# A change to a kernel

A Trainium2 kernel in raw Bass. Each change is traced through the code before it is run; then its result is given, and at the end why.

## The inputs

From the reference program:

~~~python
D_MODEL = 1024
BATCH = 1
SEQ = 256
DEPTH = 2
MLSTM_INNER = 2 * D_MODEL
MLSTM_HEADS = 4
MLSTM_HEAD_DIM = MLSTM_INNER // MLSTM_HEADS
MLSTM_CONV = 4
QKV_BLOCK = 4
MLSTM_CHUNK = 128
S5_GROUP = 16
S5_GROUPS = D_MODEL // S5_GROUP
S5_STATE = 64
S5_CHUNK = 128
DT_MIN = 0.001
DT_MAX = 0.1
D_FF = 2816
N_EXPERTS = 8
TOP_K = 2
N_EVEN = (DEPTH + 1) // 2
N_ODD = DEPTH // 2
DEEPNORM_ALPHA = (2 * DEPTH) ** 0.25
DEEPNORM_BETA = (8 * DEPTH) ** -0.25
LN_EPS = 1e-5
GRID_W = 64
CTX_LEN = 256
N_MIXERS = 3
EPS = 1e-6
ROPE_BASE = 10000.0
Q_BLOCK = 128
N_MOD = 6
MLA_HEADS = 8
MLA_NOPE = 128
MLA_ROPE = 64
MLA_V = 128
MLA_Q_RANK = 384
MLA_KV_RANK = 256
HG_HEADS = 8
HG_DK = D_MODEL // HG_HEADS
HG_DV = D_MODEL // HG_HEADS
HG_CHUNK = 64
DF_HEADS = 8
DF_DQK = D_MODEL // (2 * DF_HEADS)
DF_DV = 2 * DF_DQK
D_FF_2 = -(-(8 * D_MODEL) // (3 * 256)) * 256
N_MLA = (DEPTH + N_MIXERS - 1) // N_MIXERS
N_HG = (DEPTH + N_MIXERS - 2) // N_MIXERS
N_DF = DEPTH // N_MIXERS
def setup_inputs(seed=0):
    out = dict(first_inputs(seed))
    for name, value in second_inputs(seed + 1).items():
        if name != "x":
            out[name + "_2"] = value
    return out
def setup_inputs(seed=0):
    import zlib
    import numpy as np
    out = dict(_drawn_inputs(seed))
    spreads = {}
    factors = {'ada_b': 3.279,
     'ln_mix_g': 2.729,
     'ln_mix_b': 2.83,
     'ln_ffn_g': 2.924,
     'ln_ffn_b': 2.824,
     'mlstm_conv_b': 6.962,
     'mlstm_norm_w': 8.0,
     'mlstm_skip': 8.0,
     's5_lambda_re': 64.0,
     's5_lambda_im': 40.512,
     's5_b_re': 64.0,
     's5_b_im': 64.0,
     's5_c_re': 46.016,
     's5_c_im': 64.0,
     's5_log_dt': 55.424,
     's5_b_glu': 6.132,
     'norm1_w_2': 7.053,
     'norm2_w_2': 6.452,
     'mla_q_norm_w_2': 8.0,
     'mla_kv_norm_w_2': 8.0,
     'mla_qn_w_2': 8.0,
     'mla_qr_w_2': 8.0,
     'mla_kn_w_2': 8.0,
     'mla_kr_w_2': 8.0,
     'hg_o_norm_w_2': 27.082}
    for name, (base, spread) in spreads.items():
        noise = np.random.default_rng([zlib.crc32(name.encode()), seed]).standard_normal(out[name].shape)
        drawn = base * np.exp(spread * noise) if base else spread * noise
        out[name] = jnp.asarray(drawn.astype(out[name].dtype))
    for name, factor in factors.items():
        out[name] = (out[name] * factor).astype(out[name].dtype)
    return out
~~~

## The kernel

This version passes the check below. Parts that the changes do not touch are left out, as marked.

~~~python
from contextlib import ExitStack
import numpy as np
import concourse.bass as bass
from concourse import mybir
P = 128
F32 = mybir.dt.float32
ALU = mybir.AluOpType
ACT = mybir.ActivationFunctionType
AX = mybir.AxisListType
D = 1024
T = 256
DC = D // P
# ... lines 13 to 19 left out
HC = DH // P
CONV = 4
FF = 2816
FC = FF // P
FSTEPS = FC // 2
# ... lines 25 to 30 left out
AH = 8
# ... lines 32 to 34 left out
RING = 6
SLOT = 2048
# ... lines 37 to 56 left out
    put("before", np.tile((np.arange(NE)[None] < np.arange(NE)[:, None]).reshape(1, -1), (P, 1)))
# ... lines 58 to 97 left out
def expert_tiles():
    order, late = [], None
# ... lines 100 to 115 left out
for _h in range(AH):
    MLA_ITEMS += [("qn", _h, 1), ("qr", _h, 1)]
MLA_ITEMS += [("kn", _h, 1) for _h in range(AH)]
# ... lines 119 to 132 left out
def attention_sequence():
    seq = [("S", 0, k) for k in range(3)]
    for h in range(AH):
        for k in range(3):
            if h + 1 < AH:
# ... lines 138 to 141 left out
    return seq + [("O", AH - 1, 0)]
ATTN_SEQ = attention_sequence()
TILES = [("ada_a", 12), ("m_in", 16), ("ada_b", 36), ("m_out", 8), ("ffn0", 3 * FSTEPS), ("ada_c", 48), ("glu", 8),
         ("moe", 3 * FSTEPS * NE), ("mla_in", 3), ("mla_uq", 3), ("mla_ukv", 2), ("mla_o", 4),
         ("ffn2", 34), ("hg_z", 8), ("hg_q", 4), ("hg_i", 4), ("hg_g", 4), ("hg_o", 4),
         ("ffn3", 3 * FSTEPS)]
JOBS = [("params", 5), ("xT", 4), ("m_fold", 4), ("m_in", 16), ("m_qk", 16), ("m_fsel", 1),
        ("m_v", 8), ("m_cT", 1), ("m_rows", NH), ("m_head", 4 * NH),
# ... lines 150 to 156 stand in the diff
    _, cols = shape_constants()
    tile_of, job_of = reserve(TILES), reserve(JOBS)
    with ExitStack() as ctx:
        signals = {}
        def S(name):
            if name not in signals:
                signals[name] = ctx.enter_context(nc.semaphore(name))
            return signals[name]
        def sb(name, shape, scope=ctx):
            return scope.enter_context(nc.sbuf_tensor(name, shape, F32))
        loaded = [S(f"slot_loaded{i}") for i in range(RING)]
        tile_begun = S("tile_begun")
        bank_full = [S(f"bank_full{i}") for i in range(NB)]
        bank_out = [S(f"bank_out{i}") for i in range(NB)]
        psum = ctx.enter_context(nc.psum_tensor("psum", [P, 8, BANK], F32))
        ring = sb("ring", [P, RING, SLOT])
# ... lines 173 to 197 left out
        def wait_tile(pe, t, it=None, per=0):
            more = sum(n for m, n in more_loads.items() if m <= t and m % RING == t % RING)
            pe.wait_ge(loaded[t % RING], val(16 * (t // RING + 1 + more), it, 16 * (per // RING)))
# ... lines 201 to 203 left out
        def wait_full(eng, j, it=None, per=0):
            eng.wait_ge(bank_full[j % NB], val(j // NB + 1, it, per // NB))
        def full(ins, j):
            ins.then_inc(bank_full[j % NB], 1)
        def out_of(ins, j):
            ins.then_inc(bank_out[j % NB], 1)
        def wait_out(eng, j, it=None, per=0):
            eng.wait_ge(bank_out[j % NB], val(j // NB + 1, it, per // NB))
        def bank(j):
            return psum[:, j % NB, :]
# ... lines 214 to 271 left out
        act_in = sb("act_in", [P, DC, T])
# ... lines 273 to 275 left out
        work = ExitStack()
# ... lines 277 to 283 left out
        order_ = sb("order", [P, 2, P], first)
        earlier, slots = order_[:, 0], order_[:, 1]
# ... lines 286 to 306 left out
        work = ExitStack()
# ... lines 308 to 331 left out
        work = ExitStack()
# ... lines 333 to 357 left out
        T2 = 2 * T
        a2 = sb("a2", [P, DC, T2], second)
        ctxT = sb("ctxT", [P, DC, T], second)
        norm_gain = sb("norm_gain", [P, DC, 2], second)
        halves = (xT, ctxT)
        work = ExitStack()
# ... lines 364 to 392 left out
        work = ExitStack()
# ... lines 394 to 403 left out
        rms_sq_hg = x_rows.rearrange("p r t -> p (r t)").rearrange("p (c t) -> p c t", t=T2)
        N_GATE_UP = 2 * FSTEPS
        a2_flat = a2.rearrange("p c t -> p (c t)")
        hid_t2 = a2_flat[:, 0:FC // 2 * T].rearrange("p (k t) -> p k t", t=T)
        hid_t4_tail = a2_flat[:, FC // 2 * T:FC // 2 * T + 3 * T].rearrange("p (k t) -> p k t", t=T)
        def hid_t4(k):
            return act_in[:, k] if k < 8 else hid_t4_tail[:, k - 8]
        PRODUCT_AT = {1: (0, 0), 2: (0, 1), 5: (1, 0), 7: (1, 1), 3: (2, 0), 4: (2, 1), 6: (3, 0)}
        def product_bank(side, m):
            b, half = PRODUCT_AT[m]
            return psum[:, 4 * side + b, half * T:(half + 1) * T]
        def two_products(side, b):
            return psum[:, 4 * side + b].rearrange("p (m t) -> p m t", t=T)
        def weight_quarters(n):
            tile = ring[:, (tile_of["ffn2"] + n) % RING]
            if n < N_GATE_UP:
                v = tile.rearrange("p (e k f s) -> p e k f s", e=2, k=4, f=2)
                return {(f, e): v[:, e, :, f] for f in range(2) for e in range(2)}
            kp = 2 if (n - N_GATE_UP) % 6 < 5 else 1
            v = tile[:, 0:kp * 1024].rearrange("p (k e q f s) -> p k e q f s", k=kp, e=2, q=2, f=2)
            return {(f, e): v[:, :, e, :, f] for f in range(2) for e in range(2)}
        def weight_sums(n):
            w4 = w_sums[:, n % 2]
            if n < N_GATE_UP:
                return [w4[:, i].rearrange("p (k s) -> p k s", s=P) for i in range(4)]
            kp = 2 if (n - N_GATE_UP) % 6 < 5 else 1
            return [w4[:, i, 0:kp * 256].rearrange("p (k q s) -> p k q s", k=kp, q=2) for i in range(4)]
        work = ExitStack()
        lf = sb("lf", [P, 2, AH, T2], work)
        kf = sb("kf", [P, 2, AH, T2], work)
# ... lines 434 to 439 stand in the diff
        ek = ctxT
        qh, gsil = act_in, act_in
        inverse_o = small[:, 8:24]
        state = kf
        N_LEV = len(LEVELS) + 2
        def span(tensor, offset, dims):
            return bass.AP(tensor, offset, [[tensor.shape[1] * tensor.shape[2] * tensor.shape[3], P]] + dims)
        def queries(h, a, b):
            at = h * T + a * P
            return span(ework2, at, [[2 * b, P // (2 * b)], [AH * T + b, 2], [1, b]])
        def att_blocks(g, cross):
# ... lines 451 to 456 stand in the diff
        ffn_bufs["ffn3"] = (hid3, sil3)
        def lo_half(x, b):
            return x.rearrange("p h (n t) -> p h n t", t=2 * b)[:, :, :, 0:b]
        def hi_half(x, b):
            return x.rearrange("p h (n t) -> p h n t", t=2 * b)[:, :, :, b:2 * b]
        out_tok = ework2.rearrange("p k h t -> p (k h t)")[:, 0:2 * D].rearrange("p (a d) -> p a d", a=2)
        block = ctx.enter_context(nc.Block())
        @block.sync
        def _(sp):
            def load(t, width, shape, src, it=None, per=0):
                if it is not None or t >= RING:
                    sp.wait_ge(tile_begun, val(t - RING + 2, it, per))
                dst = ring[:, t % RING, 0:width]
                for pattern, dims in shape:
                    dst = dst.rearrange(pattern, **dims)
                sp.dma_start(dst, src).then_inc(loaded[t % RING], 16)
# ... lines 473 to 487 left out
            def ffn(t0, gate, up, down, steps=FSTEPS):
                def pair(t, s, it):
                    e = s // FSTEPS if steps > FSTEPS else 0
# ... lines 491 to 535 left out
            def stage_moe():
                w13, down = w["moe_w13"][0], w["moe_w2"][0]
                def gate_up_part(t, dst, q, i, g0, n):
                    e, c = chunk_at(q, g0)
                    src = w13[e, 2 * i * P:2 * (i + 1) * P].rearrange("(k p) (u n) -> p k u n", p=P, u=2)
                    for u in range(2):
                        sp.dma_start(dst[:, :, u, g0 * P:(g0 + n) * P], src[:, :, u, c * P:(c + n) * P]
                                     ).then_inc(loaded[t % RING], 16)
                for n, (kind, q, i) in enumerate(EXPERT_TILES):
# ... lines 545 to 549 left out
                    sp.wait_ge(tile_begun, t - RING + 2)
# ... lines 551 to 584 left out
                    load_cols(tile_of["hg_z"] + i, mat, D + 256 * i, 256)
                for i in range(4):
                    load_cols(tile_of["hg_q"] + i, mat, 256 * i, 256)
                for i in range(4):
                    load_cols(tile_of["hg_i"] + i, mat, 3 * D + 256 * i, 256)
# ... lines 590 to 614 left out
        def _(pe):
            def mm_pair(t, j, src, kc=DC, start=True, stop_=True, it=None, per_t=0, per_j=0, width=256, before=None):
# ... lines 617 to 619 left out
                for n in range(2):
                    for k in range(kc):
# ... lines 622 to 626 left out
                        if n == 0 and k == 0:
                            last.then_inc(tile_begun, 1)
# ... lines 629 to 654 left out
            def ada_step(stage, s, who, n):
# ... lines 656 to 662 left out
                for k in range(DC):
# ... lines 664 to 669 left out
                    if k in (0, DC - 1):
                        last.then_inc(tile_begun, 1)
# ... lines 672 to 710 left out
            def ffn(name, steps, ready, before_last=None):
# ... lines 712 to 715 left out
                def down(t, i, last_step=False):
                    wait_tile(pe, t)
                    wait_out(pe, step_job(name, i) + 1)
                    for n in range(DC):
                        for k in range(2):
# ... lines 721 to 725 left out
                            if n == 0 and k == 0:
                                last.then_inc(tile_begun, 1)
# ... lines 728 to 763 left out
            def stage_mlstm():
# ... lines 765 to 855 left out
                for half in range(2):
                    pe.wait_ge(S("h_out_ready"), 2 * half + 2)
                    for g in range(4):
# ... lines 859 to 862 left out
                        for n in range(2):
                            for k in range(8):
# ... lines 865 to 868 left out
                                if n == 0 and k == 0:
                                    last.then_inc(tile_begun, 1)
# ... lines 871 to 875 left out
            def stage_ffn0():
# ... lines 877 to 886 left out
                ffn("ffn0", FSTEPS, lambda k: pe.wait_ge(S("ffn0_in_ready"), k + 1), turn_b_or_c)
                layer_norm(1, lambda g: pe.wait_ge(S("ln_sum_ready"), g + 1), lambda: ada_step("c", 0, 1, 2))
                ada_step("c", 1, 1, 2)
            def stage_s5():
# ... lines 891 to 929 left out
                def glu_part(i, k0, k1):
# ... lines 931 to 934 left out
                    for n in range(2):
                        for k in range(k0, k1):
# ... lines 937 to 940 left out
                            if n == 0 and k == (DC - 1 if i else 0):
                                last.then_inc(tile_begun, 1)
# ... lines 943 to 953 left out
            def stage_moe():
# ... lines 955 to 998 left out
                def few_tokens():
                    gather_tokens()
                    def gate_up(t, q, i):
                        wait_tile(pe, t)
                        tile = ring[:, t % RING].rearrange("p (k u n) -> p k u n", k=2, u=2)
                        for r in range(3):
                            for k in range(2):
                                for g in range(4):
# ... lines 1007 to 1010 left out
                                    if (r, k, g) == (0, 0, 0):
                                        last.then_inc(tile_begun, 1)
# ... lines 1013 to 1019 left out
                    def down(t, q, i):
                        wait_tile(pe, t)
                        pe.wait_ge(S("moe_hidden_turned"), q + 1)
                        for g in (2 * i, 2 * i + 1):
# ... lines 1024 to 1026 left out
                            for r in range(3):
                                for b in range(4):
# ... lines 1029 to 1032 left out
                                    if (g % 2, r, b) == (0, 0, 0):
                                        last.then_inc(tile_begun, 1)
# ... lines 1035 to 1068 left out
                def all_tokens():
# ... lines 1070 to 1084 left out
                    for n, (kind, q, i) in enumerate(EXPERT_TILES):
                        t = tile_of["moe"] + n
                        wait_tile(pe, t)
                        if kind == "gate_up":
# ... lines 1089 to 1091 left out
                            for k in range(2):
                                for u in range(2):
                                    for g in range(4):
# ... lines 1095 to 1097 left out
                                        if (k, u, g) == (0, 0, 0):
                                            last.then_inc(tile_begun, 1)
                            if i == 3:
                                last.then_inc(S("all_full"), 1)
                        else:
                            pe.wait_ge(S("all_hidden"), q + 1)
                            for k in range(2):
                                for m in range(DC):
# ... lines 1106 to 1109 left out
                                    if k == 0 and m == 0:
                                        last.then_inc(tile_begun, 1)
# ... lines 1112 to 1123 left out
            def mm_wide(j, t, col0, rows, src, kc, width, first, before=None):
                wait_free(pe, j)
                for k in range(kc):
                    if before is not None:
                        before(k)
                    at = k * width + col0
                    last = pe.matmul(bank(j)[0:rows], ring[:, t % RING, at:at + rows], src(k), start=k == 0, stop=k == kc - 1)
                    if first and k == 0:
                        last.then_inc(tile_begun, 1)
                full(last, j)
            def rms2(i, src, n=4, between=None):
# ... lines 1135 to 1142 left out
            def both_ready(i):
                def wait(k):
                    pe.wait_ge(S("a2_lat_ready"), 8 * i + k + 1)
                    pe.wait_ge(S("a2_ctx_ready"), 8 * i + k + 1)
                return wait
            def stage_mla():
# ... lines 1149 to 1194 left out
                pe.wait_ge(S("rope_ready"), AH + 1)
                for kind, h, k in ATTN_SEQ:
                    if kind == "S":
# ... lines 1198 to 1200 left out
                        spans = [(k * P, 0, T2, 0)] if k < 2 else [(T + a * P, T, T, a * T) for a in range(2)]
# ... lines 1202 to 1213 left out
                    else:
# ... lines 1215 to 1220 left out
                        for s in range(2):
                            last = pe.matmul(psum[:, HEAD_OUT, T:T2], vtok[:, 2 + s, h * P:(h + 1) * P], probTs[h % 2][:, 4 + s],
                                             start=s == 0, stop=s == 1)
                        last.then_inc(S("head_full"), 1)
                pe.wait_ge(S("head_out"), AH)
                for i in range(8):
                    t = tile_of["mla_o"] + i // 2
                    if i % 2 == 0:
                        wait_tile(pe, t)
                    mm_wide(job_of["mla_o"] + i, t, P * (i % 2), P, lambda k: oT[:, k], DC, 256, i % 2 == 0)
# ... lines 1231 to 1238 stand in the diff
                        pe.wait_ge(S("quads_out"), n - 1)
                    quarter, sums, side = weight_quarters(n), weight_sums(n), n % 2
                    operands = {1: (quarter[0, 0], lambda k: a2[:, k, 0:T]),
                                2: (quarter[0, 1], lambda k: a2[:, 4 + k, 0:T]),
                                3: (sums[3], lambda k: a2[:, 4 + k, T:T2]),
                                5: (sums[0], lambda k: x_sums[:, 0, k]),
                                6: (sums[1], lambda k: x_sums[:, 1, k]),
                                7: (sums[2], lambda k: a2[:, k, T:T2]),
                                4: (quarter[1, 1], lambda k: x_sums[:, 2, k])}
                    for m, (held, moving) in operands.items():
                        if m == 3:
                            pe.wait_ge(S("w_sums_ready"), n + 1)
# ... lines 1251 to 1256 stand in the diff
                        if m == 2:
                            last.then_inc(S("first_full"), 1)
                    last.then_inc(S("quads_full"), 1)
                def down(n):
# ... lines 1261 to 1267 stand in the diff
                                2: (quarter[0, 1], lambda g: hid2[:, 2 * g + 1, 0:T]),
                                3: (sums[3], lambda g: hid2[:, 2 * g + 1, T:T2]),
                                5: (sums[0], lambda g: hid2[:, 2 * g, T:T2]),
                                6: (sums[1], lambda g: hid_t2[:, g]),
# ... lines 1272 to 1282 stand in the diff
                            pe.wait_ge(S("hid_t_ready"), (2 if kk else 0) + (1 if m == 6 else 2))
                        held, moving = operands[m]
                        for k in range(kp):
                            last = pe.matmul(product_bank(q, m), held[:, k, q], moving(2 * kk + k),
                                             start=kk == 0 and k == 0 and m in (1, 5, 3, 6), stop=kk == 5,
                                             skip_group_check=True)
                            if at == 0 and k == 0:
                                last.then_inc(tile_begun, 1)
                        if kk == 5 and m in (2, 6, 7, 4):
                            last.then_inc(S("down_full"), 1)
                        if kk == 5 and q == 1 and m == 3 or kk < 5 and at == 13:
                            last.then_inc(S("quads_full"), 1)
                for n in range(N_GATE_UP):
                    gate_up(n)
                for n in range(N_GATE_UP, N_GATE_UP + 12):
                    down(n)
# ... lines 1299 to 1310 stand in the diff
                    t, j = tile_of["hg_i"] + i // 2, job_of["hg_i"] + i
                    if i % 2 == 0:
                        wait_tile(pe, t)
                    wait_free(pe, j)
                    for a in range(2):
                        tok = (2 * (i % 2) + a) * P
                        for k in range(DC):
                            last = pe.matmul(bank(j)[:, a * T:(a + 1) * T], a2[:, k, tok:tok + P],
                                             ring[:, t % RING, k * 256:(k + 1) * 256], start=k == 0, stop=k == DC - 1)
                            if i % 2 == 0 and a == 0 and k == 0:
                                last.then_inc(tile_begun, 1)
                    full(last, j)
                def gates(i):
                    mm_pair(tile_of["hg_g"] + i, job_of[f"hg_g{i}"], lambda k: a2[:, k, 0:T])
                def level(lev):
                    pe.wait_ge(S("ek_ready"), lev + 1)
                    if lev == 0:
                        wait_out(pe, job_of["hg_q"] + 3)
# ... lines 1329 to 1356 left out
                wait_out(pe, job_of["hg_i"] + 7)
# ... lines 1358 to 1401 left out
            def stage_ffn3():
                rms2(3, rms_sq3, 2)
                ffn("ffn3", FSTEPS, lambda k: pe.wait_ge(S("a2_lat_ready"), 24 + k + 1))
# ... lines 1405 to 1421 left out
        def _(act):
# ... lines 1423 to 1435 left out
            def mod_rows_out(stage, s):
                act.wait_ge(tile_begun, tile_of[f"ada_{stage}"] + 2 * s + 2)
                act.activation(mod_rows, psum[:, 6, :], ACT.Copy).then_inc(S("mod_rows_out"), 1)
# ... lines 1439 to 1462 left out
            def stage_mlstm():
# ... lines 1464 to 1497 left out
                act.activation(gate_rows[0:NH, 6], gate_rows[0:NH, 6], ACT.Exp, scale=-1.0).then_inc(S("gate_rows_ready"), 1)
# ... lines 1499 to 1553 left out
            def stage_s5():
# ... lines 1555 to 1557 left out
                def mod_cols_out(s):
                    act.wait_ge(S("mod_cols_full"), s + 1)
                    turned = psum[:, 7].rearrange("p (m g x) -> p m x g", m=4, g=4)[:, :, 0:2]
                    act.activation(mods_raw[:, s], turned, ACT.Copy).then_inc(S("mod_cols_out"), 1)
                for s in range(24):
# ... lines 1563 to 1565 left out
                    if s == 0:
                        for c in range(DC):
                            act.wait_ge(S("s5_u_ready"), c + 1)
                            act.activation(xT[:, c], res[:, c], ACT.Identity, bias=ln_affine[:, 3, c:c + 1],
                                           scale=ln_affine[:, 2, c:c + 1]).then_inc(S("x_kept"), 1)
# ... lines 1571 to 1585 left out
            def stage_moe():
# ... lines 1587 to 1592 left out
                def few_tokens():
                    for g in range(16):
                        act.wait_ge(S("gathered"), g + 1)
                        act.activation(xe[:, g // 2, (g % 2) * 4 * SLOTS:(g % 2 + 1) * 4 * SLOTS],
                                       psum[:, g % 4, 0:4 * SLOTS], ACT.Copy).then_inc(S("gathered_out"), 1)
# ... lines 1598 to 1648 left out
            def rms2(i, dst, ready, halves_in, n=4):
# ... lines 1650 to 1657 left out
            def rms2_ctx(i, m, shift):
                for c in range(DC):
                    act.wait_ge(S("a2_ctx_scaled"), 4 * i + c // 2 + 1)
                    act.activation(a2[:, c, T:T2], a2[:, c, T:T2], ACT.Identity, bias=mod[:, m, shift + c, 1:2],
                                   scale=norm_gain[:, c, 1:2]).then_inc(S("a2_ctx_ready"), 1)
            def stage_mla():
                rms2(0, rms_sq, lambda c: act.wait_ge(S("x2_ready"), c // 2 + 1), (0,))
# ... lines 1665 to 1690 left out
                for kind, h, k in ATTN_SEQ:
# ... lines 1692 to 1700 left out
                    elif kind == "T":
# ... lines 1702 to 1708 left out
                        act.activation(dst, src, ACT.Copy).then_inc(S("probT_out"), 1)
                    else:
                        act.wait_ge(S("head_full"), h + 1)
                        act.activation(oT[:, h], psum[:, HEAD_OUT], ACT.Copy).then_inc(S("head_out"), 1)
            def stage_ffn2():
                rms2(1, rms_sq2, lambda c: wait_out(act, job_of["mla_o"] + c), (0, 1))
                rms2_ctx(1, 2, 24)
                def first_out(n):
                    if n >= 2:
                        act.wait_ge(S("quads_out"), n - 1)
                    act.wait_ge(S("first_full"), n + 1)
                    act.activation(first_prod[:, n % 2], product_bank(n % 2, 1), ACT.Copy).then_inc(S("first_out"), 1)
                for i in range(FSTEPS):
                    first_out(2 * i)
                    first_out(2 * i + 1)
                    act.wait_ge(S("quads_out"), 2 * i + 1)
                    act.activation(quads[:, i % 2], quads[:, i % 2], ACT.Silu).then_inc(S("gate_silu_ready"), 1)
                act.wait_ge(S("quads_out"), N_GATE_UP)
                for half in range(2):
                    for q in range(2):
                        if half:
                            act.wait_ge(S("down_out"), q + 1)
                        act.wait_ge(S("down_full"), 8 * half + 4 * q + 1)
                        act.activation(first_prod[:, q], product_bank(q, 1), ACT.Copy).then_inc(S("first_out"), 1)
            def stage_hg():
                rms2(2, rms_sq_hg, lambda c: act.wait_ge(S("x_mid_ready"), c + 1), (0, 1))
# ... lines 1735 to 1746 stand in the diff
                    out_of(act.activation(qh[:, 2 * i:2 * i + 2], bank(j).rearrange("p (a t) -> p a t", a=2), ACT.Copy), j)
                def values(i):
                    j = job_of["hg_i"] + i
                    wait_full(act, j)
                    a = 2 * (i % 2)
                    out_of(act.activation(itok[:, a:a + 2, 256 * (i // 2):256 * (i // 2 + 1)],
                                          bank(j).rearrange("p (a t) -> p a t", a=2), ACT.Copy), j)
# ... lines 1754 to 1757 left out
                def keys(lev):
# ... lines 1759 to 1763 left out
                    act.activation(lo_half(ek, b), lo_half(kf[:, 0, :, 0:T], b), ACT.Copy)
                    act.activation(hi_half(ek, b), hi_half(kf[:, 1, :, 0:T], b), ACT.Copy).then_inc(S("ek_ready"), 1)
# ... lines 1766 to 1770 left out
                for i in range(8):
                    j = job_of["hg_wk"] + i
                    wait_full(act, j)
                    out_of(act.activation(kf[:, i // 4, 2 * (i % 4):2 * (i % 4) + 2, 0:T],
                                          bank(j).rearrange("p (h t) -> p h t", h=2), ACT.Copy), j)
# ... lines 1776 to 1782 left out
            def stage_ffn3():
                rms2(3, rms_sq3, lambda c: wait_out(act, job_of["hg_o"] + c // 2), (0,), 2)
# ... lines 1785 to 1802 left out
        def _(dve):
            def affine(l, which, m, shift):
                gain, bias = col(f"ln_{which}_g{l}", 0, DC), col(f"ln_{which}_b{l}", 0, DC)
                scale, move = mod1[:, m, shift + DC:shift + 2 * DC, 0], mod[:, m, shift:shift + DC, 0]
# ... lines 1807 to 1826 left out
            def layer_norm(i, l, which, signal):
# ... lines 1828 to 1837 left out
                rstd = bank(j + 3)[:, None, 0:T].broadcast_to([P, 2, T])
# ... lines 1839 to 1923 left out
            def stage_mlstm():
# ... lines 1925 to 1977 left out
                def head_scale(h):
                    hh, rstd = hT[:, h * HC:(h + 1) * HC], h_rstd[:, h % 2:h % 2 + 1]
# ... lines 1980 to 2027 left out
            def s5_parameters():
                dt, th, lam, mag, kk, sn, hs, den, ar, ai, kr, ki, cs, t1 = (sv[:, i] for i in range(14))
# ... lines 2030 to 2243 left out
                layer_norm(3, 1, "ffn", None)
            def rms2(i, m, norm, shift, dst):
                gain = col(norm, 0, DC)[:, :, None].broadcast_to([P, DC, 2])
                dve.tensor_tensor(norm_gain[:], mod1[:, m, shift + DC:shift + 2 * DC], gain, ALU.mult)
                j, n = job_of[f"rms{i}"] + 1, 2 * len(dst)
# ... lines 2249 to 2266 stand in the diff
                    if kind != "S":
                        continue
                    name, h, n, rows, dst, weight, slots = item_of(m)
                    j = mla_job[kind, m, c]
                    st = nstat[0:rows, m % 2]
# ... lines 2272 to 2275 left out
                for i in range(AH + 1):
# ... lines 2277 to 2285 left out
                def row_max(n):
                    h, k = divmod(n, 3)
# ... lines 2288 to 2293 left out
                def scale_rows(n):
                    h, k = divmod(n, 3)
# ... lines 2296 to 2318 left out
            def stage_ffn2():
                rms2(1, 2, "norm2_w_20", 24, [a2[:, :, 0:T], a2[:, :, T:T2]])
                dve.wait_ge(S("a2_ctx_ready"), 16)
                dve.drain()
                x11, x12, x21, x22 = a2[:, 0:4, 0:T], a2[:, 0:4, T:T2], a2[:, 4:8, 0:T], a2[:, 4:8, T:T2]
                dve.tensor_tensor(x_sums[:, 0], x12, x11, ALU.subtract).then_inc(S("x_sums_ready"), 1)
                dve.drain()
                dve.tensor_tensor(x_sums[:, 1], x22, x_sums[:, 0], ALU.subtract).then_inc(S("x_sums_ready"), 1)
                dve.tensor_tensor(x12, x22, x12, ALU.subtract).then_inc(S("x_sums_ready"), 1)
                dve.drain()
                dve.tensor_tensor(x_sums[:, 2], x21, x_sums[:, 1], ALU.subtract).then_inc(S("x_sums_ready"), 1)
                def gate_up_quads(n):
                    i, side = n // 2, n % 2
                    dst = hid2[:, 2 * i:2 * i + 2].rearrange("p c t -> p (c t)") if n % 2 else quads[:, i % 2]
                    dve.wait_ge(S("quads_full"), n + 1)
                    dve.wait_ge(S("first_out"), n + 1)
# ... lines 2335 to 2341 left out
                    dve.tensor_tensor(dst[:, 3 * T:4 * T], with_two[:, 1], product_bank(side, 5), ALU.add
                                      ).then_inc(S("quads_out"), 1)
                    dve.drain()
                    if n % 2:
                        dve.wait_ge(S("gate_silu_ready"), i + 1)
                        dve.tensor_tensor(dst, dst, quads[:, i % 2], ALU.mult).then_inc(S("hid_pair_ready"), 1)
                def down_quads(half, q):
                    full, c, dst = 8 * half + 4 * q, 4 * half + 2 * q, quads[:, q]
                    def to_residual(f, k):
                        at = (2 * f + k) * T
                        return dve.scalar_tensor_tensor(halves[k][:, c + f], dst[:, at:at + T], mod[:, 2, 40 + c + f, k:k + 1],
                                                        halves[k][:, c + f], ALU.mult, ALU.add)
                    dve.wait_ge(S("first_out"), N_GATE_UP + 2 * half + q + 1)
                    dve.tensor_tensor(dst[:, 0:T], first_prod[:, q], product_bank(q, 2), ALU.add)
                    dve.wait_ge(S("down_full"), full + 2)
                    dve.tensor_tensor(with_sixth[:], first_prod[:, q], product_bank(q, 6), ALU.add)
# ... lines 2358 to 2360 left out
                    dve.tensor_tensor(with_two[:], with_sixth[:, None, :].broadcast_to([P, 2, T]), two_products(q, 1), ALU.add)
                    dve.drain()
                    dve.tensor_tensor(dst[:, 3 * T:4 * T], with_two[:, 1], product_bank(q, 5), ALU.add)
# ... lines 2364 to 2366 left out
                    dve.tensor_tensor(dst[:, T:3 * T].rearrange("p (m t) -> p m t", t=T), with_two[:],
                                      two_products(q, 2), ALU.add).then_inc(S("down_out"), 1)
                    dve.drain()
                    to_residual(0, 1).then_inc(S("x_mid_ready"), 1)
                    to_residual(1, 0).then_inc(S("x_mid_ready"), 1)
                for n in range(N_GATE_UP):
                    gate_up_quads(n)
                for half in range(2):
                    for q in range(2):
                        down_quads(half, q)
            def stage_hg():
                rms2(2, 3, "norm1_w_21", 0, [a2[:, :, 0:T], a2[:, :, T:T2]])
                dve.tensor_tensor(lbs[:, 0], col("lb", 16, 16), col("lb", 0, 16), ALU.subtract
                                  ).then_inc(S("lb_logits_ready"), 1)
# ... lines 2381 to 2401 stand in the diff
                dve.tensor_tensor(qf, qh[:], f, ALU.mult).then_inc(S("qf_ready"), 1)
                def att_out(lev):
                    for g in range(4):
                        dve.wait_ge(S("att_full"), 4 * lev + g + 1)
                        src = psum[:, NB + g].rearrange("p (h a t) -> p h a t", h=2, a=2)
# ... lines 2407 to 2414 left out
                for lev in range(1, N_LEV):
                    b = LEVELS[lev - 1] if lev < N_LEV - 1 else P
                    shape = [P, AH, T // (2 * b), b]
# ... lines 2418 to 2430 left out
                for i in range(4):
# ... lines 2432 to 2434 left out
                    out_of(dve.tensor_copy(state[:, m // AH, m % AH:m % AH + 4, T:T + P],
# ... lines 2436 to 2474 left out
        def _(pool):
# ... lines 2476 to 2565 left out
            def form_weight_sums(n):
                wait_tile(pool, tile_of["ffn2"] + n)
                if n >= 2:
                    pool.wait_ge(S("quads_full"), n - 1)
                quarter, (s1, s2, s3, s4) = weight_quarters(n), weight_sums(n)
                pool.tensor_tensor(s1, quarter[1, 0], quarter[1, 1], ALU.add)
                pool.tensor_tensor(s3, quarter[0, 0], quarter[1, 0], ALU.subtract)
                pool.drain()
                pool.tensor_tensor(s2, s1, quarter[0, 0], ALU.subtract)
                pool.drain()
                pool.tensor_tensor(s4, quarter[0, 1], s2, ALU.subtract).then_inc(S("w_sums_ready"), 1)
            wait_out(pool, job_of["mla_o"] + 7)
            for n in range(3):
# ... lines 2579 to 2585 stand in the diff
                pool.drain()
                pool.tensor_tensor(hid2[:, 2 * i, T:T2], hid2[:, 2 * i, T:T2], hid2[:, 2 * i, 0:T], ALU.subtract
                                   ).then_inc(S("hid_diff_ready"), 1)
            pool.wait_ge(S("quads_full"), N_GATE_UP)
            pool.drain()
            by_pair = hid2.rearrange("p (k e) t -> p k e t", e=2)
            for a, b in ((0, 6), (6, FC // 2)):
                pool.tensor_tensor(hid_t2[:, a:b], by_pair[:, a:b, 1, T:T2], by_pair[:, a:b, 0, T:T2], ALU.subtract
                                   ).then_inc(S("hid_t_ready"), 1)
                pool.drain()
                c = min(b, 8)
                last = pool.tensor_tensor(act_in[:, a:c], by_pair[:, a:c, 1, 0:T], hid_t2[:, a:c], ALU.subtract)
# ... lines 2598 to 2605 stand in the diff
            pool.tensor_tensor(qb, qh[:], f, ALU.mult).then_inc(S("qb_ready"), 1)
            for lev in range(1, N_LEV):
                b = LEVELS[lev - 1] if lev < N_LEV - 1 else P
                shape = [P, AH, T // (2 * b), b]
                f_lo, f_hi = lo_half(f, b)[:, :, :, 0:1], hi_half(f, b)[:, :, :, 0:1]
# ... lines 2611 to 2622 left out
def kernel(**inputs):
# ... lines 2624 to 2627 left out
    for name, a in inputs.items():
        if name.startswith("df_"):
            continue
# ... lines 2631 to 2640 left out
~~~

## The check

Each version is built for the chip and then run in the instruction-level simulator with its race detector on. The run must end, and the outputs must be finite and agree with the reference within bounds. A version can fail by a data race, a semaphore race, a deadlock, NaN or inf, wrong values, a read of memory that it has not written, or a refusal by the build. The simulator fills memory that was never written with NaN and refuses most reads of bytes that still belong to an earlier tile.

## Change 1, to the kernel above

~~~diff
--- before.py
+++ after.py
@@ -150,7 +150,7 @@
         ("m_out", 4), ("ln0", 4), ("ffn0", 2 * FSTEPS - 2), ("s_bT", 4), ("ffn0_last", 2), ("s_cT", 4), ("ln1", 4),
         ("s_pair", NPAIR), ("glu", 8), ("ln2", 4), ("router", 1), ("u_tok", 4), ("places", 1), ("ctxT", 4), ("ln3", 4), ("rms0", 3),
         ("mla_seq", len(MLA_SEQ)), ("rope", AH + 1), ("mla_o", 8), ("rms1", 3),
-        ("rms2", 3), ("hg_z", 16), ("hg_q", 4), ("hg_i", 8), ("hg_g0", 1),
+        ("rms2", 3), ("hg_q", 4), ("hg_i", 8), ("hg_g0", 1),
         ("hg_g1", 1), ("hg_wk", 8), ("hg_g2", 1), ("hg_state", 4), ("hg_g3", 1), ("hg_sums", 1), ("hg_spread", 4), ("hg_o", 4), ("rms3", 3),
         ("ffn3", 2 * FSTEPS - 2), ("ffn3_last", 2), ("outT", 4)]
 def build_program(nc, w, const, out):
@@ -434,6 +434,7 @@
         itok = sb("itok", [P, 4, D], work)
         ework2 = sb("ework2", [P, 2, AH, T], work)
         lbs = sb("lbs", [P, 3, 16], work)
+        z_spare = sb("z_spare", [P, 2, T], work)
         work.close()
         ework = a2.rearrange("p c t -> p (c t)").rearrange("p (k h t) -> p k h t", k=2, h=AH)
         qb, qf = ework2[:, 0], ework2[:, 1]
@@ -451,6 +452,16 @@
             s, t = (1, 0) if cross else (0, 0)
             at = s * AH * T2 + 2 * g * T2 + T + t
             return span(lf, at, [[T2, 2], [(-1 if cross else 1) * AH * T2 + P, 2], [1, P]])
+        z_x_sums = ework2.rearrange("p k h t -> p (k h t)").rearrange("p (i k t) -> p i k t", i=4, t=T)
+        z_w_sums = itok.rearrange("p a d -> p (a d)").rearrange("p (n i s) -> p n i s", n=2, i=4)
+        z_first, z_with_two, z_with_sixth = z_spare, act_in[:, 4:6], act_in[:, 6]
+        def z_quarters(i):
+            v = ring[:, (tile_of["hg_z"] + i) % RING].rearrange("p (e k f s) -> p e k f s", e=2, k=4, f=2)
+            return {(f, e): v[:, e, :, f] for f in range(2) for e in range(2)}
+        def z_sums(i):
+            return [z_w_sums[:, i % 2, m].rearrange("p (k s) -> p k s", s=P) for m in range(4)]
+        def z_heads(x, i):
+            return x[:, i // 4, 2 * (i % 4):2 * (i % 4) + 2].rearrange("p h t -> p (h t)")
         rms_sq3 = kf[:, 0].rearrange("p h t -> p (h t)")[:, 0:DC * T].rearrange("p (c t) -> p c t", t=T)
         hid3 = ctxT[:, 0:4].rearrange("p (b a) t -> p b a t", a=2)
         sil3 = ctxT[:, 4:8].rearrange("p (b a) t -> p b a t", a=2)
@@ -1231,8 +1242,6 @@
             def stage_ffn2():
                 rms2(1, rms_sq2)
                 t0 = tile_of["ffn2"]
-                for k in range(DC):
-                    both_ready(1)(k)
                 def gate_up(n):
                     wait_tile(pe, t0 + n)
                     if n >= 2:
@@ -1251,6 +1260,10 @@
                         if n == 0 and m in (5, 6, 7, 4):
                             pe.wait_ge(S("x_sums_ready"), {5: 1, 6: 2, 7: 3, 4: 4}[m])
                         for k in range(4):
+                            if n == 0 and m in (1, 2):
+                                pe.wait_ge(S("a2_lat_ready"), 8 + (0 if m == 1 else 4) + k + 1)
+                            if n == 0 and m == 3:
+                                pe.wait_ge(S("a2_ctx_ready"), 8 + 4 + k + 1)
                             last = pe.matmul(product_bank(side, m), held[:, k], moving(k), start=k == 0, stop=k == 3)
                             if m == 1 and k == 0:
                                 last.then_inc(tile_begun, 1)
@@ -1261,7 +1274,7 @@
                     half, kk = divmod(n - N_GATE_UP, 6)
                     wait_tile(pe, t0 + n)
                     pe.wait_ge(S("w_sums_ready"), n + 1)
-                    if half == 0:
+                    if half == 0 and kk:
                         pe.wait_ge(S("hid_diff_ready"), min(2 * kk + 2, FC // 2))
                     quarter, sums, kp = weight_quarters(n), weight_sums(n), 2 if kk < 5 else 1
                     operands = {1: (quarter[0, 0], lambda g: hid2[:, 2 * g, 0:T]),
@@ -1272,11 +1285,13 @@
                                 7: (sums[2], lambda g: hid_diff[:, g]),
                                 4: (quarter[1, 1], hid_t4)}
                     if n == N_GATE_UP:
-                        pe.wait_ge(S("quads_out"), N_GATE_UP)
-                        order = [(q, m) for m in (1, 2, 3, 5, 7, 6, 4) for q in range(2)]
+                        order = [(q, m) for q in range(2) for m in (1, 2, 3, 5, 7)] + [(q, m) for m in (6, 4) for q in range(2)]
                     else:
                         order = [(q, m) for q in range(2) for m in (1, 2, 6, 5, 7, 3, 4)]
                     for at, (q, m) in enumerate(order):
+                        if n == N_GATE_UP and m == 1:
+                            pe.wait_ge(S("quads_out"), N_GATE_UP - 1 + q)
+                            pe.wait_ge(S("hid_diff_ready"), 2)
                         if half == 1 and kk == 0 and m == 1:
                             pe.wait_ge(S("down_out"), q + 1)
                         if half == 0 and m in (6, 4) and q == 0 and kk in (0, 3):
@@ -1299,12 +1314,37 @@
                 pe.wait_ge(S("down_out"), 3)
             def stage_hg():
                 rms2(2, rms_sq_hg)
-                for i in range(16):
-                    t = tile_of["hg_z"] + i // 2
-                    if i % 2 == 0:
-                        wait_tile(pe, t)
-                    mm_wide(job_of["hg_z"] + i, t, P * (i % 2), P, lambda k: a2[:, k], DC, 256, i % 2 == 0,
-                            both_ready(2) if i == 0 else None)
+                def forget_tile(i):
+                    wait_tile(pe, tile_of["hg_z"] + i)
+                    if i >= 2:
+                        pe.wait_ge(S("quads_out"), N_GATE_UP + i - 1)
+                    quarter, sums, side = z_quarters(i), z_sums(i), i % 2
+                    operands = {1: (quarter[0, 0], lambda k: a2[:, k, 0:T]),
+                                2: (quarter[0, 1], lambda k: a2[:, 4 + k, 0:T]),
+                                3: (sums[3], lambda k: a2[:, 4 + k, T:T2]),
+                                5: (sums[0], lambda k: z_x_sums[:, 0, k]),
+                                6: (sums[1], lambda k: z_x_sums[:, 1, k]),
+                                7: (sums[2], lambda k: z_x_sums[:, 2, k]),
+                                4: (quarter[1, 1], lambda k: z_x_sums[:, 3, k])}
+                    for m, (held, moving) in operands.items():
+                        if m == 3:
+                            pe.wait_ge(S("w_sums_ready"), N_GATE_UP + 12 + i + 1)
+                        if i == 0 and m in (5, 6, 7, 4):
+                            pe.wait_ge(S("x_sums_ready"), 4 + {5: 1, 6: 2, 7: 3, 4: 4}[m])
+                        for k in range(4):
+                            if i == 0 and m in (1, 2):
+                                pe.wait_ge(S("a2_lat_ready"), 16 + (0 if m == 1 else 4) + k + 1)
+                            if i == 0 and m == 3:
+                                pe.wait_ge(S("a2_ctx_ready"), 16 + 4 + k + 1)
+                            last = pe.matmul(product_bank(side, m), held[:, k], moving(k), start=k == 0, stop=k == 3)
+                            if m == 1 and k == 0:
+                                last.then_inc(tile_begun, 1)
+                        if m == 2:
+                            last.then_inc(S("first_full"), 1)
+                    last.then_inc(S("quads_full"), 1)
+                for i in range(8):
+                    forget_tile(i)
+                pe.wait_ge(S("quads_out"), N_GATE_UP + 7)
                 for i in range(4):
                     mm_pair(tile_of["hg_q"] + i, job_of["hg_q"] + i, lambda k: a2[:, k, 0:T])
                 def values(i):
@@ -1735,12 +1775,21 @@
                 rms2_ctx(2, 3, 0)
                 act.wait_ge(S("lb_logits_ready"), 1)
                 act.activation(lbs[:, 0], lbs[:, 0], ACT.Sigmoid).then_inc(S("lb_ready"), 1)
-                for i in range(16):
-                    j = job_of["hg_z"] + i
-                    d, h = i // AH, i % AH
-                    wait_full(act, j)
-                    act.activation(lf[:, d, h], bank(j), ACT.Sigmoid)
-                    out_of(act.activation(kf[:, d, h], bank(j), ACT.Sigmoid, scale=-1.0), j)
+                def first_out(i):
+                    if i >= 2:
+                        act.wait_ge(S("quads_out"), N_GATE_UP + i - 1)
+                    act.wait_ge(S("first_full"), N_GATE_UP + i + 1)
+                    act.activation(z_first[:, i % 2], product_bank(i % 2, 1), ACT.Copy).then_inc(S("first_out"), 1)
+                def forget_out(i):
+                    act.wait_ge(S("quads_out"), N_GATE_UP + i + 1)
+                    act.activation(z_heads(kf, i), z_heads(lf, i), ACT.Sigmoid, scale=-1.0)
+                    act.drain()
+                    act.activation(z_heads(lf, i), z_heads(lf, i), ACT.Sigmoid).then_inc(S("gate_silu_ready"), 1)
+                first_out(0)
+                for i in range(1, 8):
+                    first_out(i)
+                    forget_out(i - 1)
+                forget_out(7)
                 for i in range(4):
                     j = job_of["hg_q"] + i
                     wait_full(act, j)
@@ -2249,18 +2298,19 @@
                 wait_out(dve, j)
                 dve.reciprocal(inverse_std[:, 0:n], inverse_std[:, 0:n]).then_inc(S("rms_inverse_ready"), 1)
                 wait_full(dve, j + 1)
-                for g in range(4):
-                    for k in reversed(range(len(dst))):
-                        rstd = bank(j + 1)[:, None, k * T:(k + 1) * T].broadcast_to([P, 2, T])
-                        last = dve.tensor_tensor(dst[k][:, 2 * g:2 * g + 2], halves[k][:, 2 * g:2 * g + 2], rstd, ALU.mult)
-                        if k:
-                            last.then_inc(S("a2_ctx_scaled"), 1)
-                    if g == 3:
-                        out_of(last, j + 1)
+                order = [(g, k) for k in range(2) for g in range(4)] if i in (1, 2) else [
+                    (g, k) for g in range(4) for k in reversed(range(len(dst)))]
+                for g, k in order:
+                    rstd = bank(j + 1)[:, None, k * T:(k + 1) * T].broadcast_to([P, 2, T])
+                    last = dve.tensor_tensor(dst[k][:, 2 * g:2 * g + 2], halves[k][:, 2 * g:2 * g + 2], rstd, ALU.mult)
+                    if k:
+                        last.then_inc(S("a2_ctx_scaled"), 1)
+                        continue
                     dve.drain()
                     for c in range(2 * g, 2 * g + 2):
                         dve.tensor_scalar(dst[0][:, c], dst[0][:, c], norm_gain[:, c, 0:1], mod[:, m, shift + c, 0:1],
                                           ALU.mult, ALU.add).then_inc(S("a2_lat_ready"), 1)
+                out_of(dve.drain(), j + 1)
             def stage_mla():
                 rms2(0, 2, "norm1_w_20", 0, [a2[:, :, 0:T], a2[:, :, T:T2]])
                 for kind, m, c in MLA_SEQ:
@@ -2381,21 +2431,63 @@
                 dve.wait_ge(S("lb_ready"), 1)
                 dve.tensor_scalar(lbs[:, 1], lbs[:, 0], -1.0, 1.0, ALU.mult, ALU.add)
                 dve.drain()
-                for d in range(2):
-                    for h in range(AH):
-                        i = d * AH + h
-                        wait_out(dve, job_of["hg_z"] + i)
+                x11, x12, x21, x22 = a2[:, 0:4, 0:T], a2[:, 0:4, T:T2], a2[:, 4:8, 0:T], a2[:, 4:8, T:T2]
+                t1, t2, t3, t4 = (z_x_sums[:, n] for n in range(4))
+                dve.wait_ge(S("a2_ctx_ready"), 24)
+                dve.tensor_tensor(t1, x12, x11, ALU.subtract).then_inc(S("x_sums_ready"), 1)
+                dve.drain()
+                dve.tensor_tensor(t2, x22, t1, ALU.subtract).then_inc(S("x_sums_ready"), 1)
+                dve.tensor_tensor(t3, x22, x12, ALU.subtract).then_inc(S("x_sums_ready"), 1)
+                dve.drain()
+                dve.tensor_tensor(t4, x21, t2, ALU.subtract).then_inc(S("x_sums_ready"), 1)
+                def join(i):
+                    side, dst = i % 2, z_heads(lf, i)
+                    dve.wait_ge(S("quads_full"), N_GATE_UP + 12 + i + 1)
+                    dve.wait_ge(S("first_out"), N_GATE_UP + 4 + i + 1)
+                    dve.tensor_tensor(dst[:, 0:T], z_first[:, side], product_bank(side, 2), ALU.add)
+                    dve.tensor_tensor(z_with_sixth, z_first[:, side], product_bank(side, 6), ALU.add)
+                    dve.drain()
+                    dve.tensor_tensor(z_with_two, z_with_sixth[:, None, :].broadcast_to([P, 2, T]), two_products(side, 1), ALU.add)
+                    dve.drain()
+                    dve.tensor_tensor(dst[:, T:3 * T].rearrange("p (m t) -> p m t", t=T), z_with_two,
+                                      two_products(side, 2), ALU.add)
+                    dve.tensor_tensor(dst[:, 3 * T:4 * T], z_with_two[:, 1], product_bank(side, 5), ALU.add
+                                      ).then_inc(S("quads_out"), 1)
+                    dve.drain()
+                def bound_forget(tile):
+                    dve.wait_ge(S("gate_silu_ready"), FSTEPS + tile + 1)
+                    for i in (2 * tile, 2 * tile + 1):
+                        d, h = divmod(i, AH)
                         lb, lb1 = lbs[:, 0, i:i + 1], lbs[:, 1, i:i + 1]
                         dve.tensor_scalar(lf[:, d, h], lf[:, d, h], lb1, lb, ALU.mult, ALU.add)
                         dve.tensor_scalar(kf[:, d, h], kf[:, d, h], lb1, None, ALU.mult)
+                def past_products(d):
                     dve.drain().then_inc(S("forget_ready"), 1)
                     for h in range(AH):
                         x = lf[:, d, h, T:T2] if d else lf[:, d, h, T2 - 1:T - 1:-1]
                         dve.tensor_tensor_scan(x, x, zeros[:, 0:1].broadcast_to([P, T]), 1.0, ALU.mult, ALU.add)
                     dve.drain()
+                def past_keys(d):
                     key, past = ((T + 1, T2), (T, T2 - 1)) if d else ((T, T2 - 1), (T + 1, T2))
                     dve.tensor_tensor(kf[:, d, :, key[0]:key[1]], kf[:, d, :, key[0]:key[1]], lf[:, d, :, past[0]:past[1]],
                                       ALU.mult).then_inc(S("ctx_keys_ready"), 1)
+                for i in range(4):
+                    join(i)
+                join(4)
+                for tile in range(3):
+                    bound_forget(tile)
+                join(5)
+                bound_forget(3)
+                past_products(0)
+                join(6)
+                past_keys(0)
+                bound_forget(4)
+                bound_forget(5)
+                join(7)
+                bound_forget(6)
+                bound_forget(7)
+                past_products(1)
+                past_keys(1)
                 f, k = lf[:, 0, :, 0:T], kf[:, 0, :, 0:T]
                 dve.tensor_tensor(ek[:], k, kf[:, 1, :, 0:T], ALU.add).then_inc(S("ek_ready"), 1)
                 wait_out(dve, job_of["hg_q"] + 3)
@@ -2579,7 +2671,7 @@
                 form_weight_sums(n)
             for i in range(FSTEPS):
                 for n in (2 * i + 3, 2 * i + 4):
-                    if n <= N_GATE_UP + 1:
+                    if n <= N_GATE_UP:
                         form_weight_sums(n)
                 pool.wait_ge(S("hid_pair_ready"), i + 1)
                 pool.tensor_tensor(hid_diff[:, i], hid2[:, 2 * i + 1, T:T2], hid2[:, 2 * i, T:T2], ALU.subtract)
@@ -2598,8 +2690,22 @@
                 if b > c:
                     last = pool.tensor_tensor(hid_t4_tail[:, 0:b - c], by_pair[:, c:b, 1, 0:T], hid_t2[:, c:b], ALU.subtract)
                 last.then_inc(S("hid_t_ready"), 1)
+                if a == 0:
+                    form_weight_sums(N_GATE_UP + 1)
             for n in range(N_GATE_UP + 2, N_GATE_UP + 12):
                 form_weight_sums(n)
+            pool.wait_ge(S("x_mid_ready"), DC)
+            for i in range(8):
+                wait_tile(pool, tile_of["hg_z"] + i)
+                if i >= 2:
+                    pool.wait_ge(S("quads_full"), N_GATE_UP + 12 + i - 1)
+                quarter, (s1, s2, s3, s4) = z_quarters(i), z_sums(i)
+                pool.tensor_tensor(s1, quarter[1, 0], quarter[1, 1], ALU.add)
+                pool.tensor_tensor(s3, quarter[0, 0], quarter[1, 0], ALU.subtract)
+                pool.drain()
+                pool.tensor_tensor(s2, s1, quarter[0, 0], ALU.subtract)
+                pool.drain()
+                pool.tensor_tensor(s4, quarter[0, 1], s2, ALU.subtract).then_inc(S("w_sums_ready"), 1)
             f, k = lf[:, 1, :, 0:T], kf[:, 1, :, 0:T]
             pool.wait_ge(S("forget_ready"), 2)
             wait_out(pool, job_of["hg_q"] + 3)
~~~

### Trace

1. Hunks in order.
- JOBS drops ("hg_z", 16).
- New buffer z_spare [P,2,T], 2 KiB per partition.
- New views: z_x_sums on ework2, z_w_sums on itok, z_with_two and z_with_sixth on act_in[:,4:7], plus z_quarters, z_sums and z_heads.
- PE stage_ffn2: the up-front `both_ready(1)(k)` loop goes; per-k waits come in for n == 0.
- PE down: the first step is reordered by q, with waits on quads_out and hid_diff_ready.
- PE stage_hg: forget_tile replaces mm_wide, on product banks.
- ACT: first_out and forget_out.
- DVE rms2: for i in (1,2) all k=0 reads come first, then k=1; out_of moves to a drain.
- DVE stage_hg: join, bound_forget, past_products, past_keys.
- Pool: weight sums 23 move; eight z weight sums are added.

2. Jobs. Removing 16 jobs shifts later jobs by 16. The banks used by `psum[:, NB + g]` and by layer_norm's four live jobs point to NB = 4, so bank residues are unchanged. The definition of NB is in left-out lines.

3. Views. ework2 holds 2·8·256 = 4096 floats and z_x_sums needs 4·4·256 = 4096. itok holds 4·1024 and z_w_sums needs 2·4·512. Both fit. z_heads(lf, 7) is d=1, heads 6 and 7, so tile i gives heads 2i and 2i+1, as the columns D+256·i require.

4. Is the algebra right? s1 = A21+A22, s2 = s1−A11, s3 = A11−A21, s4 = A12−s2; t1 = B12−B11, t2 = B22−t1, t3 = B22−B12, t4 = B21−t2. PRODUCT_AT puts 5 and 7 in bank 1, and 3 and 4 in bank 2. with_two = (P1+P6+P5, P1+P6+P7). Adding (P3, P4) gives f0 context and f1 latent; with_two[1]+P5 gives f1 context; P1+P2 gives f0 latent. The four quarters match dst, so wrong values do not come from here.

5. Counts. FSTEPS = 11 and N_GATE_UP = 22. After ffn2: quads_out 22, quads_full 34, first_full 22, first_out 22+4 = 26, w_sums_ready 34, x_sums_ready 4, gate_silu_ready 11. Tile 0 of hg waits w_sums 35, x_sums 5..8, first_full 23, first_out 27, quads_full 35; tile 7 waits w_sums 42 and quads_out 28 (join 5). Each but x_sums, which rises four times in all before tile 0's last products, is one increment per tile, so they agree.

6. Pool order in ffn2. The loop now forms sums 0..22; 23 follows the a == 0 part; 24..33 follow. down(22) waits w_sums_ready 23, hid_diff_ready 2, and quads_out 21 for q=0 and 22 for q=1; m=6 and m=4 need hid_t_ready 1 and 2, made before sums 23. Form 24 needs quads_full 23, given by down(22). No cycle.

7. Deadlock in hg? DVE: joins 0–4, bound 0–2, join 5, bound 3, join 6, bound 4–5, join 7, bound 6–7. ACT: first_out(i), then forget_out(i−1). bound 2 needs forget_out(2), which follows first_out(3): PE tile 3 waits quads_out 24, join 1. bound 5 needs first_out(6): tile 6 waits quads_out 27, join 4. All precede. No cycle.

8. Reuse of itok, ework2 and z_spare after ffn2's buffers: Pool waits `S("x_mid_ready"), DC`, incremented 2 per down_quads over 4 calls, and the last increment follows DVE's use of the down products. ACT and DVE writes follow rms2(2), which waits the same signal. act_in[:,4:6] as z_with_two is rewritten by qh only after forget_out(7), past quads_out 30. Closed. The full SBUF total cannot be formed.

9. The end of forget tiles: PE waits quads_out 29 (join 6), freeing banks 0–3 for hg_q. Join 7 still reads banks 4–7; level 0 uses those after ek_ready, which DVE issues after join 7. Closed.

10. Early start of products. Old code: gate_up(0) came after `both_ready(1)(k)` for all k, and hg's first mm_wide had wait_free plus both_ready(2). Now m=1, k=0 waits only `a2_lat_ready, 8 + 0 + 0 + 1` (or 16+1). What does DVE still read then? rms2 reads `bank(j + 1)[:, None, k * T:(k + 1) * T]` for eight (g,k) pairs; after two increments of a2_lat_ready only (0,0) is done. Seven reads of that bank remain, and `out_of(dve.drain(), j + 1)` is not waited for by gate_up or forget_tile.

11. Which bank is it? With r = job_of["rms1"], rms1's is (r+2)%4; rms2's base is r+3, so its is (r+5)%4. These differ in parity, so exactly one is 0 or 2. r contains NPAIR and len(MLA_SEQ), in left-out lines, so which one is not determined.
- If it is bank 0: product 1 goes to `psum[:, 0, 0:T]`, overwriting the very rstd columns that DVE reads for g = 1..3: a direct race.
- If it is bank 2: m=3 writes bank 2 after a2_ctx_ready reaches 8+5 (or 16+5). ACT's chunk 4 needs a2_ctx_scaled only to g=2; the g=3, k=1 read of the same bank stays unordered. The bytes differ (0:T against T:2T), but the Trainium skill's PSUM page states that two engines on one bank and quadrant collide even at disjoint columns.

12. Would timing hide the bank-2 case? ACT lags DVE there: four activations come before chunk 4, so the overlap may not occur in time. Products 5, 7, 6 and 4 wait x_sums_ready, which DVE gives after all its rstd reads, so banks 1 and 3 are safe. Only the even-bank cases stay open.

13. Operand rules for join: each tensor_tensor has one PSUM input and one SBUF input, and all start at partition 0. Legal.

14. Weighing: algebra, counts, slots and waits close. The one open place is the rstd bank, read by DVE while PE already writes product 1, 2 or 3 into it. By parity one of the two stages lands on an even bank: a certain race on bank 0, a possible bank conflict on bank 2. Forecast: a data race on PSUM, with a fair chance of passing if the residue falls on bank 2 and timing keeps the two accesses apart.

Verdict before the run: it fails with a data race (chance of passing: 45 in 100).

### Result

The version failed with a data race.

~~~text
PsumBankConflict: PSUM bank conflict (core 0): PE WRITE(psum) and the earlier DVE READ(psum) both use PSUM bank 2, partitions 0-31, and nothing orders them: the earlier instruction is DVE instruction #999 and engine PE is only synchronized with DVE instructions through #998.
Prior Instruction I-23337 : DVE TensorTensor out=[dt.float32@a2_set+3328:[[4096, 128], [512, 2], [1, 256]]] in=[dt.float32@ctxT_set+1536:[[2048, 128], [1, 512]], dt.float32@psum_set+1280:[[4096, 128], [0, 2], [1, 256]]] op=AluOpType.mult  update:S[a2_ctx_scaled]++1
Current Instruction I-16808 :  PE Matmult wait:S[a2_ctx_ready]>=13 out=[dt.float32@psum_set+1024:[[4096, 128], [1, 256]]] in=[dt.float32@a2_set+2304:[[4096, 128], [1, 256]], dt.float32@w_sums_set+1536:[[4096, 128], [1, 128]]] start_tensor_calc=True stop_tensor_calc=False tile_size=(128, 128) tile_position=(0, 0) 
~~~

## Trying a fix

Steps 10 to 12 found it, in the bank 2 branch: `a2_ctx_ready` 13 is 8 + 4 + 0 + 1, product 3 of `gate_up(0)`, and DVE #999 reads g = 3, k = 1 (ctxT 1536 = 6·256, psum 1280 = 2·512 + 256). PE needs rms1's closing drain.

~~~diff
--- before.py
+++ after.py
@@ -1264,4 +1264,6 @@
                                 pe.wait_ge(S("a2_lat_ready"), 8 + (0 if m == 1 else 4) + k + 1)
                             if n == 0 and m == 3:
+                                if k == 0:
+                                    wait_out(pe, job_of["rms1"] + 2)
                                 pe.wait_ge(S("a2_ctx_ready"), 8 + 4 + k + 1)
                             last = pe.matmul(product_bank(side, m), held[:, k], moving(k), start=k == 0, stop=k == 3)
~~~

`wait_out` on rms1's job 2 passes only after the drain behind all eight reads; DVE reaches it without PE's later products, so no cycle arises. The next user of that bank semaphore comes after this wait. In hg the rstd bank becomes 1, whose products 5 and 7 wait for `x_sums_ready`, issued after the reads. The main risk is a second fault in the aliased buffers or in left-out lines. Chance of passing: 80 in 100.

The patched version passed the check.

The run confirms that the conflict is gone and that no other fault shows in the simulator; the patched version was not run on a chip. The patch cures the fault: rms1's closing drain follows all eight reads of its spread bank. Products 1 and 2 keep their per-chunk starts, and only product 3's overlap with the last of those reads is given up. `forget_tile` needs no such wait, as the try's forecast says.

## Why change 1 failed

The deciding rule is in the message and on the Trainium skill's PSUM page: two engines on one bank and quadrant collide even at disjoint columns, so the read and the write need an order. Before the change the `both_ready(1)(k)` loop gave it: it waited for all eight latent and all eight context chunks before any product. ACT's last context chunk needs the last context multiply, and DVE gives the last latent chunk after the last latent multiply. A chip could return wrong data when the two overlap; not run.

The trace in hindsight. Steps 10 and 11 decided it. The result settles the residue that step 11 left open because NPAIR and len(MLA_SEQ) are not printed: rms1 spreads through bank 2, rms2 through bank 1. So the bank-0 race does not occur, in the failing version or in the patched version.

Step 14 is false in "a fair chance of passing if the residue falls on bank 2 and timing keeps the two accesses apart": the message objects because "nothing orders them", by synchronization counts, so bank 2 was as fatal to the check as bank 0. Step 12's timing question has the same answer.

To carry over. When an all-chunks wait before a PSUM write is split into per-chunk waits, count for each first write into a bank which reads and writes of the same bank and quadrant by another engine its semaphore value really covers, disjoint columns included.
